# A change to a kernel

A Trainium2 kernel in raw Bass. Each change is traced through the code before it is run; then its result is given, and at the end why.

## The inputs

From the reference program:

~~~python
D_MODEL = 1024
BATCH = 1
SEQ = 512
DEPTH = 2
N_MIXERS = 2
N_LAYERS_A = (DEPTH + 1) // 2
N_LAYERS_B = DEPTH // 2
FOX_HEADS = 16
FOX_HEAD_DIM = D_MODEL // FOX_HEADS
Q_BLOCK = 128
FOX_IN = 4 * D_MODEL + FOX_HEADS
RET_HEADS = 4
RET_QK_DIM = D_MODEL // RET_HEADS
RET_V_DIM = 2 * D_MODEL // RET_HEADS
RET_CHUNK = 128
RET_IN = 2 * RET_HEADS * RET_QK_DIM + 2 * RET_HEADS * RET_V_DIM
N_GROUPS = 4
EXPERTS_PER_GROUP = 8
N_EXPERTS = N_GROUPS * EXPERTS_PER_GROUP
TOP_K = 2
EXPERT_FF = D_MODEL // 2
MOE_BLOCK = 128
EPS = 1e-6
NEG_INF = -1e30
ROPE_BASE = 10000.0
F32 = jnp.float32
GRID_W = 64
CTX_LEN = 256
ROPE_THETA = 10000.0
NORM_EPS = 1e-6
HEAD_DIM = 64
A_HEADS = 8
A_KV_HEADS = 2
A_WINDOW = 128
A_BLOCK = 128
B_HEADS = 8
B_Q_LORA = 384
B_KV_LORA = 256
B_NOPE = 64
B_ROPE = 32
B_V = 64
B_BLOCK = 128
C_HEADS = 16
C_KH = 8
C_KW = 16
A_WIDTH = A_HEADS * HEAD_DIM
A_KV_WIDTH = A_KV_HEADS * HEAD_DIM
B_WIDTH = B_HEADS * B_V
AB_MIX = A_WIDTH + B_WIDTH
def setup_inputs(seed=0):
    out = dict(first_inputs(seed))
    for name, value in second_inputs(seed + 1).items():
        if name != "x":
            out[name + "_2"] = value
    return out
def setup_inputs(seed=0):
    import zlib
    import numpy as np
    out = dict(_drawn_inputs(seed))
    spreads = {}
    factors = {'ret_gn_gain': 5.112,
     'norm_mix': 3.351,
     'router_group_b': 4.847,
     'router_expert_b': 5.041,
     'norm_final': 2.852,
     'ctx_2': 2.843,
     'ada_b_2': 7.329,
     'norm_g_2': 8.0,
     'a_sink_2': 8.0,
     'b_q_norm_g_2': 8.0,
     'b_w_uq_2': 4.763,
     'b_kv_norm_g_2': 8.0,
     'c_rpb_2': 7.887}
    for name, (base, spread) in spreads.items():
        noise = np.random.default_rng([zlib.crc32(name.encode()), seed]).standard_normal(out[name].shape)
        drawn = base * np.exp(spread * noise) if base else spread * noise
        out[name] = __import__('jax').numpy.asarray(drawn.astype(out[name].dtype))
    for name, factor in factors.items():
        out[name] = (out[name] * factor).astype(out[name].dtype)
    return out
~~~

## The kernel

This version passes the check below. Parts that the changes do not touch are left out, as marked.

~~~python
from contextlib import ExitStack
import numpy as np
import concourse.bass as bass
from concourse import mybir
F32 = mybir.dt.float32
U32 = mybir.dt.uint32
ALU = mybir.AluOpType
ACT = mybir.ActivationFunctionType
AXX = mybir.AxisListType.X
P = 128
D = 1024
KC = D // P
SEQ, CTX = 512, 256
NT, NCT = SEQ // P, CTX // P
NTA = NT + NCT
BANK = 512
EPS = 1e-6
NEG = -1e30
FOX_H, DH = 16, 64
# ... lines 20 to 34 left out
LATE = 2
C_ID, C_CAUSAL, C_ANTI, C_ONES, C_BEFORE = 0, 128, 256, 384, 512
# ... lines 37 to 66 left out
        for at, fn in ((at_cos, np.cos), (at_sin, np.sin)):
# ... lines 68 to 80 left out
    for at, name in ((V_MIX, "norm_mix"), (V_FFN, "norm_ffn"), (V_NG, "norm_g_2"), (V_C, "c_2"), (V_CC, "c_ctx_2"),
                     (V_GN, "ret_gn_gain"), (V_BQ, "b_q_norm_g_2"), (V_BKV, "b_kv_norm_g_2"), (V_END, "ada_b_2")):
# ... lines 83 to 90 left out
    at = GRID - 1 - n // 2
    wide[:, :, at:at + n] = rpb
    return np.stack([wide[:, :, GRID - 1 - q:2 * GRID - 1 - q] for q in range(GRID)], 1)
def build(nc, io):
    ctx = ExitStack()
    with ctx:
        def sb(name, shape, dt=F32):
            return ctx.enter_context(nc.sbuf_tensor(name, shape, dt))
# ... lines 99 to 103 left out
        def dram(name, shape):
            return nc.dram_tensor(name, shape, F32, kind="Internal").ap()
        H = sb("H", [P, NT, D])
        HC = sb("HC", [P, NCT, D])
        XT = sb("XT", [P, KC, NTA * P])
# ... lines 109 to 111 left out
        modc = sb("modc", [P, 2, 24, 2])
# ... lines 113 to 130 left out
        psum = ctx.enter_context(nc.psum_tensor("psum", [P, 8 * BANK], F32))
# ... lines 132 to 134 left out
        ident = cst[:, C_ID:C_ID + P]
        ones = cst[:, C_ONES:C_ONES + P]
        def bank(i, n=BANK, p=P):
            return psum[0:p, i * BANK:i * BANK + n]
        def region(at, *shape):
            n = int(np.prod(shape))
            assert at + n <= arena_f, (at, shape)
            v = arena[:, at:at + n]
            names = "abcd"[:len(shape)]
            if len(shape) == 1:
                return v
            return v.rearrange(f"p ({' '.join(names)}) -> p {' '.join(names)}",
                               **{m: s for m, s in zip(names, shape)})
        class Count:
            def __init__(self, name):
                self.sem, self.n = sem(name), 0
            def on(self, ins):
                self.n += 1
                ins.then_inc(self.sem, 1)
# ... lines 154 to 163 left out
            def add(cls, *pieces):
                u = len(cls.units)
                cls.units.append(pieces)
                cls.per[u % RING] += 16 * len(pieces)
                cls.value.append(cls.per[u % RING])
                return u
# ... lines 170 to 176 left out
            def load(cls, sp, u):
                if u >= RING:
                    sp.wait_ge(*cls.freed[u - RING])
                for at, k, n, src in cls.units[u]:
                    sp.dma_start(cls.view(u, at, k, n), src.rearrange("(k p) n -> p k n", p=P))\
                        .then_inc(w_ready[u % RING], 16)
# ... lines 183 to 192 left out
            def inline(self):
                timeline.remove(self)
                return self
            def s(self, name):
                return sem(f"{self.kind or self.tag}_{name}")
            def at(self, name):
                return sum(x.totals().get(name, 0) for x in self.earlier)
            def till(self, name, k):
                return self.s(name), self.at(name) + k
            def pe(self, pe): pass
# ... lines 203 to 205 left out
            def sp(self, sp): pass
        class Start(Stage):
            ZERO = rt[:, 0:8, :].rearrange("p a b -> p (a b)")
            def act(self, act):
                act.dma_start(cols[:, 0:V_END], io["vectors"][:, 0:V_END]).then_inc(self.s("vec"), 16)
                act.dma_start(adab[:, :], io["vectors"][:, V_END:V_END + 48]).then_inc(self.s("vec"), 16)
                act.dma_start(sinkb[:, :], io["vectors"][:, V_END + 48:V_END + 56]).then_inc(self.s("vec"), 16)
# ... lines 213 to 222 left out
            def sp(self, sp):
                for t in range(NT):
                    sp.dma_start(H[:, t, :], io["x"][0, t * P:(t + 1) * P, :]).then_inc(self.s(f"rows{t}"), 16)
                    if t == 0:
                        sp.dma_start(cst[:, :], io["consts"]).then_inc(self.s("const"), 16)
        def clear_blocks(sp):
            sp.dma_start(HC[:, :, :], io["ctx_2"][0].rearrange("(t p) d -> p t d", p=P)).then_inc(sem("start_context"), 16)
# ... lines 230 to 305 left out
            def pe(self, pe):
                pe.wait_ge(self.s("rows_a"), self.at("rows_a") + self.totals()["rows_a"])
                if self.side > 1:
                    pe.wait_ge(self.s("rows_v"), self.at("rows_v") + self.totals()["rows_v"])
                for c in range(self.chunks):
                    for t in range(self.tiles):
                        i = pe.transpose(bank(c % 8)[:, t * P:(t + 1) * P], self.scaled[:, t, c * P:(c + 1) * P], ident)
                    i.then_inc(self.s("turned"), 1)
        QUARTERS = (0, 0), (0, 1), (1, 0), (1, 1)
        class RawNorm(Stage):
# ... lines 316 to 333 left out
            def pe(self, pe):
                for g in range(2):
                    self.rows_there(pe, g)
                    for c in range(KC):
                        for t in range(2):
                            i = pe.transpose(bank(4 * g + c // 2)[:, c % 2 * 2 * P + t * P:c % 2 * 2 * P + (t + 1) * P],
                                             self.row(2 * g + t)[:, c * P:(c + 1) * P], ident)
                        if c % 2:
                            i.then_inc(self.s("turned"), 1)
                for g in range(2):
                    pe.wait_ge(self.s("rstd"), self.at("rstd") + g + 1)
                    pe.wait_ge(self.s("rows_a"), self.at("rows_a") + 3 + g)
                    pe.matmul(bank(2 + g, 2 * P), ones, self.DIAG[:, g, :], start=True, stop=True).then_inc(self.s("spread"), 1)
# ... lines 347 to 365 left out
            def diagonals(self, dve, r):
                for g in range(2):
                    dve.tensor_tensor(self.DIAG[:, g, :].rearrange("p (t n) -> p t n", t=2), ident.unsqueeze(1).broadcast_to([P, 2, P]),
                                      r[:, 2 * g:2 * g + 2].unsqueeze(2).broadcast_to([P, 2, P]), ALU.mult).then_inc(self.s("rstd"), 1)
# ... lines 370 to 416 left out
        class Products(Stage):
# ... lines 418 to 422 left out
            gate = None
# ... lines 424 to 431 left out
            def job(self, eng, fill, take, units=(), release=(), n_banks=1, after=(), scratch=False, onto=None, needs=()):
# ... lines 433 to 438 left out
                else:
                    bs = [self.on[(self.banks + i) % self.width] for i in range(n_banks)]
                    self.banks += n_banks
                j = dict(eng=eng, fill=fill, take=take, units=units, banks=bs, release=release,
                         k=self.count[eng], scratch=scratch, index=self.fills, needs=needs, filled=(),
                         after=[*after, *(self.holder[b] for b in bs if b in self.holder)])
                for b in bs:
                    self.holder[b] = j
                self.jobs.append(j)
                return j
            def side(self, eng, take, units=(), filled=(), needs=()):
                self.count[eng] += 1
                j = dict(eng=eng, fill=None, take=take, units=units, banks=(), k=self.count[eng], scratch=False,
# ... lines 452 to 457 stand in the diff
                for j in self.jobs[first:last]:
                    if not j["fill"]:
                        continue
                    for a in j["after"]:
# ... lines 462 to 468 stand in the diff
                    eng.wait_ge(self.s("taken_" + who), self.at("taken_" + who) + self.count[who])
            def drains(self, eng, who, first=0, last=None):
                for j in self.jobs[first:last]:
                    if j["eng"] == who:
                        if j["fill"]:
                            eng.wait_ge(self.s("filled"), self.at("filled") + j["index"])
                        else:
                            for u in j["units"]:
                                self.weights.wait(eng, u)
                        for f in j["filled"]:
                            eng.wait_ge(self.s("filled"), self.at("filled") + f["index"])
                        for n in j["needs"]:
# ... lines 481 to 487 stand in the diff
                    pool.wait_ge(self.s("taken_p"), self.at("taken_p") + self.count["p"])
            def dve(self, dve):
                self.drains(dve, "v")
            def act(self, act):
# ... lines 492 to 497 stand in the diff
                for c in range(k):
                    i = pe.matmul(ps[0][0:cols_[1] - cols_[0], 0:ntok], w[:, c, cols_[0]:cols_[1]],
                                  x[:, c, tok:tok + ntok], start=(c == 0), stop=(c == k - 1))
                return i
            return fill
        def mm_R(u, at, k, n, c0, width, x, t, weights=Weights):
            def fill(pe, ps):
                w = weights.view(u, at, k, n)
                for c in range(k):
                    i = pe.matmul(ps[0][:, 0:width], x[:, c, t * P:(t + 1) * P], w[:, c, c0:c0 + width],
                                  start=(c == 0), stop=(c == k - 1))
                return i
            return fill
        def turn(srcs):
            def fill(pe, ps):
                for n, s in enumerate(srcs):
                    w = s.shape[-1]
                    i = pe.transpose(ps[0][0:w, n * P:(n + 1) * P], s, ident)
                return i
            return fill
        def copy_out(side, dst, scale=None):
            def take(eng, ps):
# ... lines 520 to 528 left out
        def act_out(dst, func):
            def take(eng, ps):
# ... lines 531 to 545 left out
        class Sevens:
# ... lines 547 to 550 left out
            def quarter(self, h, s):
# ... lines 552 to 555 left out
            def token_sum(self, n):
# ... lines 557 to 559 left out
                needs = {2: (1,), 4: (2,)}.get(n, ())
# ... lines 561 to 565 left out
            def weight_sums(self, u, tokens=False, eng="v"):
# ... lines 567 to 573 left out
                self.t2 = self.p.side(eng, lambda dve, ps: dve.tensor_tensor(self.T2, w(1, 1), self.T1, ALU.subtract), units=(u,),
                                      filled=[self.last["p6"]] if "p6" in self.last else [],
                                      needs=[self.t1, *([self.last["t4"]] if "t4" in self.last else [])])
# ... lines 577 to 580 left out
            def fill(self, A, B, tokens_first, onto=False):
                def fill(pe, ps):
                    for i in range(2):
                        for c in range(4):
                            x, w = (A[:, c, i * P:(i + 1) * P], B[:, c, :]) if tokens_first else (B[:, c, i * P:(i + 1) * P], A[:, c, :])
                            m = pe.matmul(ps[0][:, 2 * P * i:2 * P * (i + 1)], x, w, start=(not onto and i == 0 and c == 0), stop=(c == 3),
                                          skip_group_check=True)
                    return m
                return fill
            def unit(self, u, tokens_first, out=None, scale=None, func=None, then=None, lead=False, hook=None, post=None, early=None, when=None):
# ... lines 591 to 605 left out
                def taker(s, m, plus):
                    if hook:
                        return lambda dve, ps: hook(dve, s, m, view(ps), plus)
                    def take(dve, ps):
# ... lines 610 to 631 left out
                gate = p.gate if lead else None
                def gated_fill(n, fill):
                    def gated(pe, ps):
                        pe.wait_ge(*gate[n])
# ... lines 636 to 642 left out
                p6 = p.job("v", self.fill(S[1], self.T2, tokens_first), lambda dve, ps: added(self.U2, view(ps), self.P1)(dve),
                           after=[self.t2, *([self.sums[2]] if 2 in self.sums else [])], needs=[p1, *was("c12", "c21")])
                if not lead:
                    p2 = second()
                t4 = p.side("v", lambda dve, ps: dve.tensor_tensor(w(1, 0), w(1, 0), self.T2, ALU.subtract), filled=[p2], needs=[self.t2])
                p7 = p.job("v", self.fill(S[2], w(0, 1), tokens_first), lambda dve, ps: added(self.U3, view(ps), self.U2)(dve),
                           after=[self.t3, *([self.sums[3]] if 3 in self.sums else [])], needs=[p6, *was("c22")])
# ... lines 650 to 657 left out
                c12 = p.job("v", self.fill(S[3], w(1, 1), tokens_first, True), taker(0, 1, self.U2), onto=p5, units=(u,), release=(1,),
                            after=[self.sums[4]] if 4 in self.sums else [], needs=[p6], scratch=bool(hook))
# ... lines 660 to 665 left out
        class OutProj(Stage):
# ... lines 667 to 680 left out
            def jobs(self):
# ... lines 682 to 686 left out
            def pe(self, pe):
                Weights.wait(pe, self.u)
# ... lines 689 to 700 left out
            def spread(self, pe, g):
                pe.wait_ge(self.s("diag"), self.at("diag") + g + 1)
                if g:
                    pe.wait_ge(self.s("gate"), self.at("gate") + g)
# ... lines 705 to 709 left out
            def dve(self, dve):
                for g in self.gates():
                    if g:
                        dve.wait_ge(self.s("gate"), self.at("gate") + g)
# ... lines 714 to 716 left out
                for n, (t, half) in enumerate(self.jobs()):
# ... lines 718 to 723 left out
                    if half == 0 and t in (0, NT):
                        dve.wait_ge(self.s("gate"), self.at("gate") + 1 + t // NT)
# ... lines 726 to 729 left out
            def pool(self, pool):
                if self.layer is None:
                    return
                for n, (t, half) in enumerate(self.jobs()):
                    dst = self.row(t)[:, half * BANK:(half + 1) * BANK]
                    pool.wait_ge(self.s("added"), self.at("added") + n + 1)
                    pool.tensor_tensor(dst, self.tmp[:, n % 2, :], dst, ALU.add).then_inc(self.s("summed"), 1)
            def act(self, act):
                for g in self.gates():
                    act.wait_ge(self.s("spread"), self.at("spread") + g + 1)
                    act.activation(self.gate[:, g, :], psum[:, 6 * BANK:8 * BANK], ACT.Copy).then_inc(self.s("gate"), 1)
        class Attend(Stage):
            kind = "attend"
# ... lines 743 to 748 stand in the diff
                self.P = region(0, 4, 768)
                self.PT = region(3072, 2, 2, 6, P)
                self.parts, self.unit, self.first, self.pairs = [], [], [0], []
                self.more(heads, nq, window, scores, keys, v, out)
            def more(self, heads, nq, window, scores, keys, v, out):
                self.parts.append((window, scores, keys, v, out, nq))
                k = len(self.parts) - 1
                for pair in range(heads // 2):
                    self.pairs.append((k, pair, len(self.unit)))
                    for r in range(2 * nq):
                        self.unit.append((k, 2 * pair + r % 2, r // 2))
# ... lines 760 to 778 left out
            def steps(self):
                return range(self.units + self.LAG + 3)
# ... lines 781 to 783 left out
            def pe(self, pe):
                for n in self.steps():
                    if n < self.units:
                        if n >= self.depth:
                            pe.wait_ge(self.s("exp"), self.at("exp") + n - self.depth + 1)
                        k, h, i = self.unit[n]
                        masks = self.add(i) if self.add and self.masks_on_pe else []
                        for c0, c1, lhsT, rhs in self.parts[k][1](h, i):
                            here = [a for a in masks if c0 <= a[0] < c1]
                            ins = pe.matmul(self.s_at(n, c0, c1), lhsT, rhs, start=True, stop=True)
                            for m0, m1, mask in here:
                                ins = pe.matmul(self.s_at(n, m0, m1), ident, mask, start=False, stop=True,
                                                skip_group_check=True)
                        ins.then_inc(self.s("scored"), 1)
                    u = n - self.LAG
                    if 0 <= u < self.units:
# ... lines 800 to 805 stand in the diff
                    earlier = [g[0] for w in (u - 1, u - 2) if w >= 0 for g in self.groups(w) if g[1] == b]
                    if earlier:
                        pe.wait_ge(self.s("pt"), self.at("pt") + earlier[0] + 1)
                    for j in range(k):
                        i = pe.transpose(bank(b)[:, j * P:(j + 1) * P], self.P[:, u % 4, (k0 + j) * P:(k0 + j + 1) * P], ident)
                    i.then_inc(self.s("turned"), 1)
            def weigh(self, pe, m):
# ... lines 813 to 823 stand in the diff
                for n in self.steps():
                    u = n - self.LAG
                    if 0 <= u < self.units:
                        m = u // 2
                        if m >= 2:
                            act.wait_ge(self.s("weighed"), self.at("weighed") + m - 1)
                        for item, b, k0, k in self.groups(u):
                            act.wait_ge(self.s("turned"), self.at("turned") + item + 1)
                            act.activation(self.PT[:, m % 2, u % 2, k0:k0 + k, :],
                                           bank(b)[:, 0:k * P].rearrange("p (k q) -> p k q", k=k), ACT.Copy)\
                                .then_inc(self.s("pt"), 1)
                    if n < self.units:
                        h = self.unit[n][1]
                        self.before_exp(act, n)
                        act.wait_ge(self.s("max"), self.at("max") + n + 1)
                        if n >= 4:
                            act.wait_ge(self.s("turned"), self.at("turned") + self.first[n - 3])
                        lo, hi = self.window(n)
                        if self.sink:
# ... lines 843 to 848 stand in the diff
                k, h, i = self.unit[n]
                adds = self.add(i) if self.add and not self.masks_on_pe and k == 0 else []
                for c0, c1, a in adds:
                    ins = dve.tensor_tensor(self.s_at(n, c0, c1), self.s_at(n, c0, c1), a, ALU.add)
                if adds:
                    dve_step.then(dve, ins)
                ins = dve.tensor_reduce(sm[:, 0, n:n + 1], self.s_at(n, *self.window(n)), AXX, ALU.max, negate=True)
                if self.sink:
                    dve_step.then(dve, ins)
                    ins = dve.tensor_tensor(sm[:, 0, n:n + 1], sm[:, 0, n:n + 1], self.nsink[:, h:h + 1], ALU.min)
                return ins
            def dve(self, dve):
                ends = {(self.pairs + [(0, 0, self.units)])[p + 1][2]: p for p in range(len(self.pairs))}
                for n in self.steps():
# ... lines 863 to 866 left out
                        self.normalise(dve, n - 1)
                    u = n - self.LAG - 1
                    if u in ends:
                        p = ends[u]
# ... lines 871 to 877 stand in the diff
                rs = sm[:, 1, n:n + 1]
                if self.sink:
                    dve_step.then(dve, dve.tensor_tensor(rs, rs, sm[:, 3, n:n + 1], ALU.add))
                dve_step.then(dve, dve.reciprocal(sm[:, 2, n:n + 1], rs))
                p = self.P[:, n % 4, 0:hi - lo]
                dve.tensor_scalar(p, p, sm[:, 2, n:n + 1], None, ALU.mult).then_inc(self.s("norm"), 1)
        class Sinks(Attend):
            def maximum(self, dve, n):
                k, h, i = self.unit[n]
# ... lines 887 to 899 left out
        def seven_proj(tag, halves, w, layer):
            p = Products(tag)
            us = [Weights.add((0, KC, BANK, w[:, BANK * b:BANK * (b + 1)])) for b in range(2)]
            use_units(p, *us)
            GATE, DIAG, TMP = region(0, D), region(1024, KC, P), region(2048, 4, 2, 256)
            sevens = Sevens([region(12288 + 1024 * a, 4, 256) for a in range(4)], region(4096, 4, 256), region(5120, 4, 256), halves).begin(p)
            def diagonals(dve, ps):
                for c in range(KC):
                    i = dve.tensor_scalar(DIAG[:, c, :], ident, modc[:, layer, 16 + c, 0:1], None, ALU.mult)
                return i
            laid = p.side("v", diagonals)
            gate = []
            def spread_gate():
                for half in range(2):
                    def fill(pe, ps, half=half):
                        for c in range(4):
                            i = pe.matmul(ps[0][:, c * P:(c + 1) * P], ones, DIAG[:, half * 4 + c, :], start=(c == 0), stop=(c == 3),
                                          skip_group_check=True)
                        return i
# ... lines 919 to 922 left out
            for b in range(2):
                def gated(dve, s, m, sums, plus, b=b):
# ... lines 925 to 929 left out
                    if plus is not None:
                        dve_step.then(dve, dve.tensor_tensor(tmp, sums, plus, ALU.add))
                        sums = tmp
# ... lines 933 to 938 left out
                def add(s, m, made, b=b):
                    if b and s != m:
                        return
                    dst = place_of(b, s, m)
                    added[b, s, m] = p.side("p", lambda pool, ps: pool.tensor_tensor(dst, TMP[:, 2 * s + m], dst, ALU.add), needs=[made])
# ... lines 944 to 947 left out
        class LastProj(OutProj):
            Y, G, JUNK = region(4096, NT, D), region(8192, D), region(9216, D)
            def act(self, act):
                act.dma_start(self.G, io["final_g_2"].partition_broadcast(P)).then_inc(sem("last_gain"), 16)
                super().act(act)
                for t in range(NT):
# ... lines 954 to 956 left out
                    act.activation(self.JUNK, H[:, t, :], ACT.Square, accum_out=st[:, 0, t:t + 1]).then_inc(sem("last_squared"), 1)
            def sp(self, sp):
                Weights.load(sp, self.unit)
                for t in range(NT):
                    sp.wait_ge(sem("last_made"), t + 1)
                    sp.dma_start(io["out"][0, t * P:(t + 1) * P, :], self.Y[:, t, :]).then_inc(sem("last_stored"), 16)
                sp.wait_ge(sem("last_stored"), 16 * NT)
            def made(self, dve, t):
# ... lines 965 to 968 left out
                dve.scalar_tensor_tensor(self.Y[:, t, :], H[:, t, :], r, self.G, ALU.mult, ALU.mult).then_inc(sem("last_made"), 1)
# ... lines 970 to 986 left out
        class RouteProj(OutProj):
# ... lines 988 to 1041 left out
            def pe(self, pe):
                if self.ready:
                    pe.wait_ge(*self.ready)
                Weights.wait(pe, self.u)
# ... lines 1046 to 1086 left out
            def act(self, act):
# ... lines 1088 to 1097 left out
                def scale(g):
                    act.wait_ge(*self.n("rstd", g + 1))
                    act.wait_ge(*self.n("squared", 2 * g + 2))
                    for t in range(2 * g, 2 * g + 2):
                        act.activation(self.rows[:, t, :], H[:, t, :], ACT.Copy, scale=st[:, 3, t:t + 1]).then_inc(self.r("rowed"), 1)
# ... lines 1103 to 1121 left out
            A = rt[:, 2:4, :].rearrange("p k (t e) -> p k t e", t=NT)
# ... lines 1123 to 1214 left out
                def add(n):
                    t, half = self.jobs()[n]
                    dst = H[:, t, half * BANK:(half + 1) * BANK]
                    dve.wait_ge(self.s("filled"), self.at("filled") + n + 1)
                    dve.tensor_tensor(dst, bank(self.bank0 + n % 4), dst, ALU.add).then_inc(self.s("added"), 1)
# ... lines 1220 to 1320 left out
            def add(cls, *pieces):
                u = len(cls.units)
                cls.units.append(pieces)
                cls.per[u % 2] += 16 * len(pieces)
                cls.value.append(cls.per[u % 2])
                return u
# ... lines 1327 to 1333 left out
            def load(cls, pool, u):
                if u >= 2:
                    pool.wait_ge(*cls.freed[u - 2])
                for at, k, n, src in cls.units[u]:
                    pool.dma_start(cls.view(u, at, k, n), src.rearrange("(k p) n -> p k n", p=P)).then_inc(cls.loaded[u % 2], 16)
# ... lines 1339 to 1356 left out
        class ContextLane(Stage):
# ... lines 1358 to 1377 left out
            def norm_act(self, act, rows, junk):
                act_step.then(act, act.activation(junk, HC[:, 0, :], ACT.Square, accum_out=s2[:, 0, 0:1]))
                act.activation(junk, HC[:, 1, :], ACT.Square, accum_out=s2[:, 0, 1:2]).then_inc(self.norm.s("squares"), 1)
                act.wait_ge(*self.norm.till("rstd", 1))
                act.activation(rows[:, 0, :], HC[:, 0, :], ACT.Copy, scale=s2[:, 3, 0:1]).then_inc(self.norm.s("rows_a"), 1)
# ... lines 1383 to 1416 left out
        class ContextMixing(ContextLane):
            W0 = ContextLane.W0
            ZT, QA = region(W0, KC, CTX), region(W0 + 2048, 4, CTX)
            KA, VA = region(W0 + 3072, CTX), region(W0 + 3328, NCT, P)
            CQT, CKVT, VB = region(W0 + 3584, 3, CTX), region(W0 + 4352, 2, CTX), region(W0 + 4864, NCT, 256)
            PX, PTX = region(W0 + 5376, 2, NCT, CTX), region(W0 + 6400, 2, NCT, CTX)
            KR = region(W0 + 7424, CTX)
            CQ, CKV = (region(W0 + 7680, Q_LORA), region(W0 + 4352, Q_LORA)), region(W0 + 4864, NCT, KV_LORA)
            ROWS, JUNK = region(W0 + 2048, NCT, D), region(W0 + 4096, D)
# ... lines 1426 to 1429 left out
            def jobs(self):
                w = io["ab_in_w_2"][0]
                X, CW = self.XC, ContextWeights
# ... lines 1433 to 1552 left out
            def steps(self, e, part):
                if 11 <= e < 21:
                    return [(e - 11, 0, 8)] if part else []
                if 24 <= e < 27:
                    return [(8 + 2 * (e - 24) + part, 8, 12)]
                if 28 <= e < 31:
                    return [(12 + 2 * (e - 28) + part, 12, 16)]
                return []
# ... lines 1561 to 1719 left out
        class ContextValues(ContextLane):
            W0 = ContextLane.W0
            ZT, GATE, DIAG = region(W0, KC, CTX), region(W0 + 2048, D), region(W0 + 3072, KC, P)
            TMP, ROWS, JUNK = region(W0 + 4096, 2, 256), region(W0 + 4608, NCT, D), region(W0 + 6656, D)
# ... lines 1724 to 1758 left out
            def pe(self, pe, e, part):
                if not part:
                    return
                if e == 5:
                    pe.wait_ge(self.s("fetched"), 16)
                self.out.pe(pe, *in_share(e, 5, 13, 10))
                if e == 14:
                    self.out.all_taken(pe)
                    self.norm_pe(pe, self.ROWS)
                if e == 15:
                    self.normed(pe)
                self.last.pe(pe, *in_share(e, 15, 27, 16))
# ... lines 1771 to 1842 left out
            def s(self, name):
                return sem(f"{self.tag if name[:2] == 'x_' else self.kind}_{name}")
# ... lines 1845 to 2139 left out
        class CombineNorm(RawNorm):
            JUNK = region(3 * NT * D, D)
# ... lines 2142 to 2164 left out
        class CombineNorms(RawNorm):
            Z = region(2 * NT * D, NT, D)
            G, JUNK = HC[:, 0, :], region(13312, D)
# ... lines 2168 to 2217 left out
            def sp(self, sp):
                for u in self.us:
                    Weights.load(sp, u)
                if not self.half:
                    clear_blocks(sp)
# ... lines 2223 to 2257 left out
        def use_units(stage, *us):
            def sp(eng):
                for u in us:
                    Weights.load(eng, u)
            stage.sp = sp
# ... lines 2263 to 2290 left out
            def fill(pe, ps):
                w = Weights.view(unit, 0, KC, 512)
                for c in range(KC):
                    for g in range(4):
                        i = pe.matmul(ps[0][32 * g:32 * g + 32, 0:P], cmod[:, c, :], w[:, c, g * P:(g + 1) * P],
                                      start=(c == 0), stop=(c == KC - 1))
                return i
# ... lines 2298 to 2308 left out
        def fox():
            QT, KT = region(12288, 8, SEQ), region(16384, 8, SEQ)
            V, GT = region(20480, NT, 512), region(22528, 4, SEQ)
# ... lines 2312 to 2316 left out
            def small(pool):
                pool.dma_start(wr[:, :, 0:FOX_H], w[:, 4 * D:4 * D + FOX_H].rearrange("(c p) g -> p c g", p=P)).then_inc(sem("forget_w"), 16)
                pool.dma_start(bf[0:FOX_H], io["fox_b_f"][0].unsqueeze(1)).then_inc(sem("forget_w"), 16)
# ... lines 2320 to 2323 left out
            for g in range(2):
# ... lines 2325 to 2334 left out
                def forget(p=p):
                    def fill(pe, ps):
                        pe.wait_ge(*p.gate[3])
                        for k in range(KC):
                            i = pe.matmul(ps[0][0:FOX_H, :], wr[:, k, 0:FOX_H], XT[:, k, 0:SEQ], start=(k == 0), stop=(k == KC - 1))
                        return i
# ... lines 2341 to 2364 left out
        def place(tag):
            return next(k for k, stage in enumerate(timeline) if stage.tag == tag)
# ... lines 2367 to 2379 left out
        R_SUM, R_COS, R_SIN = (region(15360 + 512 * a, 2, 256) for a in range(3))
        R_BN, R_MV = region(24000, NT, 6), region(24064, NT, 2)
        class Retain(Stage):
# ... lines 2383 to 2388 left out
            def sp(self, sp):
                self.inner.sp(sp)
# ... lines 2391 to 2409 left out
            def dve(self, dve):
# ... lines 2411 to 2414 left out
                self.inner.drains(dve, "v", 0, self.lead)
# ... lines 2416 to 2425 left out
                self.inner.drains(dve, "v", self.lead, self.first)
                for c in range(0, 4, 2):
                    i = self.take(dve, c)
                i.then_inc(self.s("laid"), 1)
                self.inner.drains(dve, "v", self.first)
# ... lines 2431 to 2442 left out
            def act(self, act):
                roots(self, act, NT)
                self.inner.drains(act, "a", 0, self.first)
                for c in range(1, 4, 2):
                    i = self.take(act, c)
                i.then_inc(self.s("laid"), 1)
                self.inner.drains(act, "a", self.first)
# ... lines 2450 to 2532 left out
        def tok_T(p, us, at, k, n, cs, x, dst, take_of, eng, ctx_too=True, release=False):
# ... lines 2534 to 2538 left out
        ZT_A, ZT_B = region(9216, 4, SEQ), region(24000, 4, SEQ)
        def mixer_a():
            QT, KT = region(12288, 8, SEQ), region(18432, 2, SEQ)
            V, ZT = region(19968, NTA, P), ZT_A
            QR, KR, TMP = region(0, NT, 512), region(2048, NT, P), region(2560, 4, 256)
            QSUM = region(17408, 2, 256)
# ... lines 2545 to 2623 left out
        class LoraNorms(Stage):
# ... lines 2625 to 2635 left out
            def act(self, act):
                for i, (k, t) in enumerate(self.items):
# ... lines 2638 to 2641 left out
                    if t == NT - 1:
                        ins = act.nop()
                        ins.then_inc(self.s("squares"), 1)
# ... lines 2645 to 2649 left out
            JUNK = region(8704, 512)
# ... lines 2651 to 2666 left out
            def pe(self, pe):
                self.p.all_taken(pe)
                for i, (k, c) in enumerate(self.places()):
                    pe.wait_ge(self.s("scaled"), NT * (k + 1))
                    src, dst, gain = self.target(i)
                    rows = self.sides[k][0]
                    for t in range(NT):
                        ins = pe.transpose(src[:, t * P:(t + 1) * P], rows[:, t, c * P:(c + 1) * P], ident)
                    ins.then_inc(self.s("turned"), 1)
        class LoraProducts(Products):
            norms, latents, rest = None, None, 0
            def pe(self, pe):
                super().pe(pe)
                self.norms.pe(pe)
            def act(self, act):
                self.drains(act, "a", 0, self.rest)
                self.norms.act(act)
                self.drains(act, "a", self.rest)
                self.norms.out_act(act)
            def dve(self, dve):
                self.drains(dve, "v", 0, self.rest)
                self.norms.dve(dve)
                self.drains(dve, "v", self.rest)
                self.norms.out_dve(dve)
        def mixer_b():
            cqT, ckvT, KR = region(12288, 3, NTA * P), region(14592, 2, NTA * P), region(16128, NTA, B_ROPE)
            QT, KT = region(16320, 4, NTA * P), region(19392, 4, NTA * P)
            V = region(22464, NTA, 256)
            CQ, CKV = region(4608, NTA, Q_LORA), region(6912, NTA, KV_LORA)
            TMP = region(8448, 4, 64)
# ... lines 2697 to 2705 left out
            for t in range(NT):
                s = "va"[t % 2]
                latents[0].append(p.job(s, mm_R(u1, 0, KC, 384, 0, 384, XT, t), copy_out(s, CQ[:, t, :]), units=(u1,),
                                        release=(1,) if t == NT - 1 else ()))
# ... lines 2710 to 2712 left out
            for t in range(NT):
                def take(dve, ps, t=t):
# ... lines 2715 to 2720 left out
                latents[1].append(p.job("v", mm_R(u2, 0, KC, 288, 0, 288, XT, t), take, units=(u2,),
                                        release=(1,) if t == NT - 1 else (), scratch=True))
# ... lines 2723 to 2725 left out
            QR, KRW = region(0, 2, 4, B_QK), region(768, 2, 4, B_QK)
            TQ = region(1536, 4, 64)
            scale = B_QK ** -0.5
            for g in range(2):
# ... lines 2730 to 2739 left out
                for t in range(NT):
# ... lines 2741 to 2754 left out
                    for which, fill, take, buf, dst, sc in (
                            (0, mm_R(uq, 0, 3, 384, 0, 384, cqT, t), takeq, QR, QT, scale),
                            (1, mm_R(uq, 1152, 2, 512, 0, 512, ckvT, t), takek, KRW, KT, None)):
                        made = p.job("v", fill, take, units=(uq,), release=(1,) if which and t == NT - 1 else (),
                                     after=[turned[which][t % 2]] if turned[which][t % 2] else [], scratch=True)
                        def later(t=t, buf=buf, dst=dst, sc=sc, made=made):
                            def take(eng, ps):
# ... lines 2762 to 2773 left out
        class Neighbours(Attend):
            table = 1
            TT = region(22528, 2, 2, 14, GRID)
            def load(self, pool, h):
                for j0, p0 in ((1, 0), (0, GRID)):
                    pool.dma_start(self.TT[p0:p0 + GRID, h // 2 % 2, h % 2], io["bands"][self.h0 + h, :, j0:j0 + 14, :])\
                        .then_inc(self.s(f"bias{h // 2 % 2}"), 16)
            def maximum(self, dve, n):
                seg, h, i = self.unit[n]
# ... lines 2783 to 2785 left out
                at = (6 - 2 * i) * GRID
                m, x = sm[:, 0, n:n + 1], self.s_at(n, P, P + SEQ)
                dve_step.then(dve, dve.tensor_reduce(m, self.s_at(n, P + SEQ, P + SEQ + CTX), AXX, ALU.max))
# ... lines 2789 to 2799 stand in the diff
                    pool.wait_ge(self.s(s), self.at(s) + 64 * (h // 4 + 1))
                    pool.tensor_tensor(x, x, cst[:, C_WIN:C_WIN + GRID].unsqueeze(1).broadcast_to([P, 14, GRID]), ALU.add)\
                        .then_inc(self.s("banded"), 1)
        class BandProducts(FetchingProducts):
            neighbours = None
            def pool(self, pool):
                for h in range(4):
                    self.neighbours.load(pool, h)
                super().pool(pool)
                self.neighbours.band(pool, range(4))
        def mixer_c():
            w = io["c_in_w_2"][0]
# ... lines 2812 to 2818 stand in the diff
                us = [Weights.add((0, KC, 512, w[:, D * i + 512 * g:D * i + 512 * (g + 1)])) for i in range(4)]
                use_units(p, *us)
                if g:
                    p.slack = {(e, "pool"): 1 for e in ("pe", "act", "dve")}
                rows = lambda hh: slice(hh * DH, (hh + 1) * DH)
                def queries(s, m, QT=QT):
                    return [(QT[half, hh, 2 * m:2 * m + 2, 256 * s:256 * (s + 1)], lambda x, hh=hh: x[rows(hh)])
                            for hh in range(2) for half in (slice(0, DH), slice(DH, P))]
# ... lines 2827 to 2838 left out
                sevens.begin(p).weight_sums(us[0], tokens=(g == 0), eng="v")
                sevens.unit(us[0], False, queries, scale=DH ** -0.5, then=lambda: sevens.weight_sums(us[1]), lead=True)
                sevens.unit(us[1], False, latent_keys, then=lambda: sevens.weight_sums(us[2]))
                sevens.unit(us[2], True, whole(V[:, 0:NT]), then=lambda: sevens.weight_sums(us[3]))
                sevens.unit(us[3], False, turned_whole(ZT), func=ACT.Silu)
                def scores(h, i, QT=QT, KT=KT):
                    q = QT[:, h % 2, h // 2, i * P:(i + 1) * P]
                    return [(P, 4 * P, q[0:DH], KT[0:DH, h, :]), (4 * P, 7 * P, q[DH:P], KT[DH:P, h, :])]
                a = Neighbours(f"na{g}", 8, NT, lambda i: (P, P + 768), scores,
                               lambda i: range(NTA), lambda h, kt, V=V: V[:, kt, h * DH:(h + 1) * DH],
# ... lines 2849 to 2859 stand in the diff
        for part in parts:
            part()
        block = ctx.enter_context(nc.Block())
# ... lines 2863 to 2889 left out
def kernel(**inputs):
# ... lines 2891 to 2896 left out
    io = {k[3:]: nc.dram_tensor(k, a.shape, mybir.dt.from_np(a.dtype), kind="ExternalInput").ap() for k, a in arrays.items()}
    io["out"] = nc.dram_tensor("out", (1, SEQ, D), F32, kind="ExternalOutput").ap()
# ... lines 2899 to 2901 left out
~~~

## The check

Each version is built for the chip and then run in the instruction-level simulator with its race detector on. The run must end, and the outputs must be finite and agree with the reference within bounds. A version can fail by a data race, a semaphore race, a deadlock, NaN or inf, wrong values, a read of memory that it has not written, or a refusal by the build. The simulator fills memory that was never written with NaN and refuses most reads of bytes that still belong to an earlier tile.

## Change 1, to the kernel above

~~~diff
--- before.py
+++ after.py
@@ -452,6 +452,8 @@
                          needs=needs, filled=filled, after=())
                 self.jobs.append(j)
                 return j
+            def place(self, b):
+                return bank(b)
             def taken(self, eng, j):
                 eng.wait_ge(self.s("taken_" + j["eng"]), self.at("taken_" + j["eng"]) + j["k"])
             def pe(self, pe, first=0, last=None):
@@ -462,7 +464,7 @@
                         self.taken(pe, a)
                     for u in j["units"]:
                         self.weights.wait(pe, u)
-                    i = j["fill"](pe, [bank(b) for b in j["banks"]])
+                    i = j["fill"](pe, [self.place(b) for b in j["banks"]])
                     i.then_inc(self.s("filled"), 1)
             def all_taken(self, eng):
                 for who in "va":
@@ -481,7 +483,7 @@
                             self.taken(eng, n)
                         if j["scratch"] and j["k"] > 1:
                             eng.wait_ge(self.s("taken_" + who), self.at("taken_" + who) + j["k"] - 1)
-                        j["take"](eng, [bank(b) for b in j["banks"]]).then_inc(self.s("taken_" + who), 1)
+                        j["take"](eng, [self.place(b) for b in j["banks"]]).then_inc(self.s("taken_" + who), 1)
             def pool_sums(self, pool):
                 if self.count["p"]:
                     self.drains(pool, "p")
@@ -492,6 +494,9 @@
                 self.drains(act, "a")
             def pool(self, pool):
                 self.drains(pool, "p")
+        class HalfBankProducts(Products):
+            def place(self, b):
+                return psum[:, 256 * b:256 * (b + 1)]
         def mm_T(u, at, k, n, cols_, x, tok, ntok, weights=Weights):
             def fill(pe, ps):
                 w = weights.view(u, at, k, n)
@@ -743,6 +748,16 @@
             LAG = 3
             table = 0
             nsink = rt[:, 11, 0:8]
+            OUT = 6, 7
+            inner = None
+            def share(self, n):
+                k, m = len(self.inner.jobs), len(self.steps())
+                return k * max(n, 0) // m, k * (max(n, -1) + 1) // m
+            def sp(self, sp):
+                if self.inner:
+                    self.inner.sp(sp)
+            def out_at(self, pair):
+                return self.OUT[pair % len(self.OUT)] * BANK
             def __init__(self, tag, heads, nq, window, scores, keys, v, out, add=None, sink=False, masks_on_pe=False):
                 super().__init__(tag)
                 self.heads, self.add, self.sink, self.masks_on_pe = heads, add, sink, masks_on_pe
@@ -800,6 +815,8 @@
                         self.turn(pe, u)
                     if u >= 2 and u % 2 == 0 and u <= self.units:
                         self.weigh(pe, u // 2 - 1)
+                    if self.inner:
+                        self.inner.pe(pe, *self.share(n))
             def turn(self, pe, u):
                 pe.wait_ge(self.s("norm"), self.at("norm") + u + 1)
                 for item, b, k0, k in self.groups(u):
@@ -813,11 +830,12 @@
                 k, h, i = self.unit[2 * m]
                 keys, pair, v = self.keys(2 * m), self.pair_of(2 * m), self.parts[k][3]
                 pe.wait_ge(self.s("pt"), self.at("pt") + self.first[2 * m + 2])
-                if i == 0 and pair >= 2:
-                    pe.wait_ge(self.s("out"), self.at("out") + pair - 1)
+                if i == 0 and pair >= len(self.OUT):
+                    pe.wait_ge(self.s("out"), self.at("out") + pair + 1 - len(self.OUT))
+                at = self.out_at(pair) + i * P
                 for n, kt in enumerate(keys):
                     for hh in range(2):
-                        ins = pe.matmul(psum[hh * DH:(hh + 1) * DH, (6 + pair % 2) * BANK + i * P:(6 + pair % 2) * BANK + (i + 1) * P],
+                        ins = pe.matmul(psum[hh * DH:(hh + 1) * DH, at:at + P],
                                         v(h + hh, kt), self.PT[:, m % 2, hh, n, :], start=(n == 0), stop=(n == len(keys) - 1))
                 ins.then_inc(self.s("weighed"), 1)
             def act(self, act):
@@ -843,6 +861,10 @@
                             act.activation(sm[:, 3, n:n + 1], sinkb[:, h:h + 1], ACT.Exp, bias=sm[:, 0, n:n + 1])
                         act.activation(self.P[:, n % 4, 0:hi - lo], self.s_at(n, lo, hi), ACT.Exp,
                                        bias=sm[:, 0, n:n + 1], accum_out=sm[:, 1, n:n + 1]).then_inc(self.s("exp"), 1)
+                    if self.inner and n:
+                        self.inner.drains(act, "a", *self.share(n - 1))
+                if self.inner:
+                    self.inner.drains(act, "a", self.share(n)[0])
             def before_exp(self, act, n):
                 pass
             def maximum(self, dve, n):
@@ -871,7 +893,12 @@
                         k, pair, at = self.pairs[p]
                         out, nq = self.parts[k][4](pair), self.parts[k][5]
                         dve.wait_ge(self.s("weighed"), self.at("weighed") + u // 2)
-                        dve.tensor_tensor(out, bank(6 + p % 2)[:, 0:nq * P], out, ALU.mult).then_inc(self.s("out"), 1)
+                        o = psum[:, self.out_at(p):self.out_at(p) + nq * P]
+                        dve.tensor_tensor(out, o, out, ALU.mult).then_inc(self.s("out"), 1)
+                    if self.inner and n:
+                        self.inner.drains(dve, "v", *self.share(n - 1))
+                if self.inner:
+                    self.inner.drains(dve, "v", self.share(n)[0])
             def normalise(self, dve, n):
                 lo, hi = self.window(n)
                 dve.wait_ge(self.s("exp"), self.at("exp") + n + 1)
@@ -2789,11 +2816,18 @@
                 dve_step.then(dve, dve.tensor_tensor_reduce(x, x, tt[:, at:at + SEQ], 1.0, m, ALU.add, ALU.max, m))
                 return dve.tensor_scalar(m, m, -1.0, None, ALU.mult)
             def pool(self, pool):
-                for pair in range(1, self.heads // 2 - 1):
-                    pool.wait_ge(self.s("max"), self.at("max") + 2 * NT * pair)
-                    for h in range(2 * pair + 2, 2 * pair + 4):
-                        self.load(pool, h)
-                    self.band(pool, range(2 * pair + 2, 2 * pair + 4))
+                for n in self.steps():
+                    pair = n // (2 * NT)
+                    if n % (2 * NT) == 0 and 1 <= pair < self.heads // 2 - 1:
+                        pool.wait_ge(self.s("max"), self.at("max") + 2 * NT * pair)
+                        for h in range(2 * pair + 2, 2 * pair + 4):
+                            self.load(pool, h)
+                    if n % (2 * NT) == 2 and 1 <= pair < self.heads // 2 - 1:
+                        self.band(pool, range(2 * pair + 2, 2 * pair + 4))
+                    if self.inner and n:
+                        self.inner.drains(pool, "p", *self.share(n - 1))
+                if self.inner:
+                    self.inner.drains(pool, "p", self.share(n)[0])
             def band(self, pool, heads):
                 for h in heads:
                     x, s = self.TT[:, h // 2 % 2, h % 2], f"bias{h // 2 % 2}"
@@ -2812,7 +2846,8 @@
             sevens = Sevens([region(18432 + 1024 * a, 4, 256) for a in range(4)], region(0, 4, 256), region(1024, 4, 256))
             for g in range(2):
                 QT, KT = region(6144, 2, 4, SEQ), region(10240, 8, NTA // 2 * P)
-                V, ZT = region(13312, NTA, 512), region(16384, 4, SEQ)
+                V = region(13312, NTA, 512)
+                ZT = region(16384, 4, SEQ) if g else HC[:, :, :].rearrange("p (r a) n -> p r (a n)", r=1).rearrange("p r (c n) -> p (r c) n", c=4)
                 p = BandProducts(f"pc{g}")
                 p.pairs = [(KT[DH:P, hh::2, P:3 * P], context_k_c[hh * DH:(hh + 1) * DH, 4 * g:4 * (g + 1), :]) for hh in range(2)]
                 p.pairs.append((V[:, NT:NTA, :], context_v_c[:, :, 512 * g:512 * (g + 1)]))
@@ -2849,11 +2884,37 @@
                                lambda r, ZT=ZT: ZT[:, r, :])
                 a.h0 = 8 * g
                 p.neighbours = a
-                u = Weights.add((0, 4, D, io["c_out_w_2"][0][512 * g:512 * (g + 1), :]))
-                if g:
-                    LastProj(f"oc{g}", u, 4, ZT, NT, 1).unit = u
-                else:
-                    use_units(OutProj(f"oc{g}", u, 4, ZT, NT, 1), u)
+                if not g:
+                    first_gate = ZT
+                    continue
+                us = [Weights.add((0, 4, D, io["c_out_w_2"][0][512 * k:512 * (k + 1), :])) for k in range(2)]
+                a.OUT = 6,
+                GATE, DIAG, TMP = region(18432, D), region(19456, KC, P), region(20480, 4, 256)
+                x = a.inner = HalfBankProducts("oc0", width=2, on=(14, 15)).inline()
+                def diagonals(dve, ps):
+                    for c in range(KC):
+                        i = dve.tensor_scalar(DIAG[:, c, :], ident, modc[:, 1, 16 + c, 0:1], None, ALU.mult)
+                    return i
+                laid = x.side("v", diagonals)
+                gate = []
+                for quarter in range(4):
+                    def fill(pe, ps, quarter=quarter):
+                        for c in range(2):
+                            i = pe.matmul(ps[0][:, c * P:(c + 1) * P], ones, DIAG[:, quarter * 2 + c, :], start=(c == 0), stop=(c == 1),
+                                          skip_group_check=True)
+                        return i
+                    gate.append(x.job("a", fill, lambda act, ps, quarter=quarter: act.activation(GATE[:, 256 * quarter:256 * (quarter + 1)], ps[0], ACT.Copy),
+                                      after=[laid]))
+                sums = []
+                for n in range(4 * NT):
+                    t, at = n // 4, slice(256 * (n % 4), 256 * (n % 4 + 1))
+                    made = x.job("v", mm_R(us[0], 0, 4, D, at.start, 256, first_gate, t),
+                                 lambda dve, ps, n=n, at=at: dve.tensor_tensor(TMP[:, n % 4, :], ps[0], GATE[:, at], ALU.mult),
+                                 units=(us[0],), release=(1,) if n == 4 * NT - 1 else (), needs=[gate[n % 4], *sums[max(0, n - 4):max(0, n - 3)]])
+                    sums.append(x.side("p", lambda pool, ps, t=t, n=n, at=at: pool.tensor_tensor(H[:, t, at], TMP[:, n % 4, :], H[:, t, at], ALU.add),
+                                       needs=[made]))
+                use_units(x, us[0])
+                LastProj("oc1", us[1], 4, ZT, NT, 1).unit = us[1]
         parts = [lambda: Start("start"), fox, lambda: moe(0, free_in_fox), retention, lambda: moe(1, free_in_retention),
                  mixer_a, mixer_b,
                  lambda: mod_norms(1), mixer_c]
~~~

### Trace

1. Hunks in order.
- `Products.place(b)` replaces `bank(b)` in `pe` and `drains`; same banks by default.
- `HalfBankProducts.place(b)` gives `psum[:, 256*b:256*(b+1)]`.
- `Attend` gains `OUT = 6, 7`, `inner`, `share`, `sp`, `out_at`.
- `Attend.pe` issues `inner.pe(pe, *share(n))` at each step.
- `weigh` writes at `out_at(pair) + i*P` and waits on `out` by `len(OUT)`.
- `Attend.act` and `Attend.dve` drain inner jobs of `share(n-1)`, plus a tail; the `out` read uses `out_at(p)`.
- `Neighbours.pool` becomes a step loop, with `band` at step offset 2 and inner "p" drains.
- `ZT` for g=0 moves into `HC`.
- `OutProj("oc0")` is removed. `na1` gets `OUT = 6,` and inner `oc0` on places 14, 15, with GATE 18432, DIAG 19456, TMP 20480. `LastProj("oc1")` uses `us[1]`.

2. Stages without `inner`. With `OUT = 6, 7`, `out_at(pair)` is `(6 + pair % 2) * BANK` and the wait is `pair + 1 - 2 = pair - 1` for pair >= 2. Both equal the old expressions, so fox, mixers a and b, and `na0` are unchanged here.

3. `na1` with `OUT = 6,`. Every pair writes bank 6, columns `i*128`, i = 0..3. Pair 1, i = 0 waits `out >= 1`; pair 3 waits `out >= 3`. The DVE read of pair p increments `out` to p+1, so the next pair's first matmul follows it. Is there a cycle? units = 32, LAG = 3, steps 0..37. The read of pair 0 has u = 8, n = 12, and waits `weighed >= 4`, which is weigh(3) at PE step u = 8, n = 11. weigh(4), opening pair 1, is at u = 10, n = 13. DVE step 12 needs only PE work of steps up to 12, so the wait is met.

4. Job list of `oc0`. Index 0 is `laid` (v, k=1). Indices 1..4 are gates 0..3 (a, k=1..4). Then made n is at 5+2n and sum n at 6+2n, n = 0..15, giving 37 jobs. With k = 37, m = 38: share(0) = (0,0), share(1) = (0,1), share(n) = (n-1, n), share(37) = (36,37). So job j is filled at PE step j+1 and drained at step j+2. The tail `share(37)[0] = 36` drains sum 15 on pool. Every job is issued once.

5. Places. `bs = on[(banks + i) % width]` alternates 14, 15. Place 14 is columns 3584..3839 and place 15 is 3840..4095. Bank 7 spans 3584..4095, so both places lie in bank 7, on all 128 partitions. Gates 0..3 take 14, 15, 14, 15; made 0 takes 14, made 1 takes 15, and so on. `holder` is keyed by b, so a fill waits only for the take of the job two fills back, which used the same half.

6. Is the fill of one half ordered against the read of the other half? Gate 0 fill, PE step 2: waits `taken_v >= 1` (laid), writes 3584..3839, `filled` = 1. Gate 0 take, ACT end of step 3: waits `filled`, then `act.activation(GATE[:, 0:256], ps[0], ACT.Copy)` reads bank 7. Gate 1 fill, PE end of step 3: `after = [laid]` only, as `holder` has no entry for 15; it writes 3840..4095.
The other PE waits of step 3 are `exp >= 3 - depth + 1` and `norm >= 1` for turn(0). They concern ACT work of steps up to 3 at most, issued before the gate 0 take. The gate 0 take follows ACT's waits `turned` for u = 0 and `max >= 4`, which cover PE's turn(0) and scores(3), both issued before the gate 1 fill. Nothing joins the two accesses in either direction.
The Trainium skill, page "PSUM — Partial Sum Buffer", states that a TensorE write and a ScalarE or VectorE access on the same bank and quadrant collide even at disjoint columns, and that PSUM must be guarded by bank and quadrant, not by address. This is an unordered bank conflict in bank 7.

7. The pattern repeats. Gate 2 fill (step 4, half 14) waits for gate 0's take but not gate 1's take (ACT end of step 4, half 15). Made 0 fill (step 6, half 14) waits for gate 2's take, while ACT reads half 15 for gate 3 at step 6. For made n+1, filled at step 8+2n, against the DVE take of made n at step 7+2n: PE step 8+2n waits `norm >= u+1` with u = 5+2n, which is normalise at DVE step 6+2n, before that take. That pair is also unordered by the printed waits.

8. Accumulation bits. `start=True` on half 15 clears bits for all of bank 7, but the group on half 14 is complete by then: the same PSUM page says matmuls start and complete in program order, and each fill's matmuls are contiguous. In the gate fill, c = 0 starts and c = 1 overwrites cleared columns. The values would be right were it not for the collision.

9. SBUF regions. GATE 18432..19455, DIAG 19456..20479 and TMP 20480..21503 overlay the first three of the four Sevens token sums 18432..22527. These are last read in `pc1`, the previous stage, and g = 1 is the last user. TT starts at 22528; P and PT lie in 0..6143; ZT of g = 1 is 16384..18431. No overlap within `na1`. The stage barrier (lines 2863 to 2889) is left out.

10. TMP and H. Made n writes `TMP[:, n % 4]`. For n = 4, `sums[0:1]` is sum 0, the reader of slot 0; for n = 15, `sums[11:12]`; for n < 4 the slice is empty. Sum n has `needs=[made]` and touches only SBUF, legal on GpSimd. The 16 sums cover disjoint `H[:, t, at]`. The made take has one PSUM input and waits for `gate[n % 4]`, which wrote `GATE[:, at]`. These orders are closed.

11. `ZT` in `HC`. `[P, 2, 1024]` becomes `[P, 1, 2048]`, then `[P, 4, 512]`, matching `[4, SEQ]`. It is written by `turned_whole(ZT)` in `pc0`, multiplied in `na0`, and read as `first_gate` in `na1`; `pc1` writes the arena ZT instead. The last earlier readers of `HC` are in left-out lines.

12. Pool loop and weights. Pair 1 loads at n = 8 after `max >= 8` and bands at n = 10; pair 2 at 16 and 18, matching `range(1, 3)`. Sum 1 drains at pool step 10 after `band`, which waits only on DMA; DVE needs sum 0 first at made 4, step 15. No cycle appears. `us[0]` is now added after g = 1's four units, and is loaded through `Attend.sp`, in timeline order. The `totals` accounting of the inlined `oc0` and the release code are left out.

13. Weighing. Steps 2 to 4 and 8 to 12 close, or rest on left-out lines that show no fault. The fault of steps 6 and 7 is structural: two halves of bank 7 are guarded by address only, so PE writes and ACT or DVE reads of the bank lack an ordering on every schedule. The first case is gate 1's fill against gate 0's copy at step 3 of `na1`. The forecast is a data race as a PSUM bank conflict; it would pass only if the detector tracked PSUM by bytes.

Verdict before the run: it fails with a data race (chance of passing: 22 in 100).

### Result

The version failed with a data race.

~~~text
PsumBankConflict: PSUM bank conflict (core 0): Activation READ(psum) and the earlier PE WRITE(psum) both use PSUM bank 7, partitions 0-31, and nothing orders them: the earlier instruction is PE instruction #7624 and engine Activation is only synchronized with PE instructions through #7622.
Prior Instruction I-12917 :  PE Matmult out=[dt.float32@psum_set+3968:[[4096, 128], [1, 128]]] in=[dt.float32@arena_set+19840:[[26624, 128], [1, 128]], dt.float32@cst_set+384:[[1240, 128], [1, 128]]] start_tensor_calc=False stop_tensor_calc=True tile_size=(128, 128) tile_position=(0, 0)  update:S[products_filled]++1
Current Instruction I-16484 : ACT Activation wait:S[products_filled]>=379 out=[dt.float32@arena_set+18432:[[26624, 128], [1, 256]]] in=[dt.float32@psum_set+3584:[[4096, 128], [1, 256]], 0, 1, 0] func=ActivationFunctionType.Copy  update:S[products_taken_a]++1
~~~

## Trying a fix

Step 6 found it: PE #7624, writing column 3968, is gate 1's second matmul; Activation reads 3584 for gate 0, ordered only through #7622. One place makes `holder` guard bank 7. The inner Pool tail also lacks the completion wait that `pool_sums` has.

~~~diff
--- before.py
+++ after.py
@@ -2829,4 +2829,5 @@
                 if self.inner:
                     self.inner.drains(pool, "p", self.share(n)[0])
+                    pool.wait_ge(self.inner.s("taken_p"), self.inner.at("taken_p") + self.inner.count["p"])
             def band(self, pool, heads):
                 for h in heads:
@@ -2891,5 +2892,5 @@
                 a.OUT = 6,
                 GATE, DIAG, TMP = region(18432, D), region(19456, KC, P), region(20480, 4, 256)
-                x = a.inner = HalfBankProducts("oc0", width=2, on=(14, 15)).inline()
+                x = a.inner = HalfBankProducts("oc0", width=1, on=(14,)).inline()
                 def diagonals(dve, ps):
                     for c in range(KC):
~~~

Every fill now waits for the preceding fill's take, so bank 7 has one owner. Gate 1's fill at PE step 3 waits for ACT's step 3, whose inputs PE issued earlier in that step; later fills follow the same order, so no cycle appears. The Pool wait counts 16 issued sums. Hidden risks are the stage barrier, weight accounting and the final projection in left-out lines, but a pass is more likely. Chance of passing: 80 in 100.

The patched version passed the check.

The run confirms that one place closes the conflict; the patched version was not run on a chip. "Every fill now waits for the preceding fill's take" applies from gate 1's fill on; gate 0's fill has none before it and waits for `laid`. The patch cures the fault and gives up overlapping a fill with the previous take. Whether the added Pool wait is needed rests on the left-out stage barrier.

## Why change 1 failed

The Trainium skill, page "PSUM — Partial Sum Buffer", gives the rule: PSUM is guarded by bank and quadrant, so disjoint columns do not separate two engines. Before the change `pe` and `drains` used `bank(b)`, and the keys of `holder` were whole banks. With the change, keys 14 and 15 are two halves of bank 7, so `holder` no longer orders accesses to the whole bank.

A chip would be harmed if the accesses overlap (not run): that page reports `PSUM_COLLISION`, status 1004, and mostly wrong data for the reader.

The trace in hindsight. Step 6 decided it: it named the pair in the message. Step 7's repeats are the same fault and vanish with `on=(14,)`. Step 13's doubt is settled: between two engines in PSUM the detector goes by bank and quadrant, not by bytes alone. Steps 9, 11 and 12 rested partly on left-out lines; the patched version leaves the regions, `ZT` in `HC` and the weight order as they were, adds one wait at the end of the Pool loop, and passes.

To carry over. When a change splits PSUM into slots smaller than a bank, map each slot to its bank and check that any two accesses to the same bank and quadrant by different engines among TensorE, ScalarE and VectorE are ordered, two reads included, and not only those to the same slot.
